# A change to a kernel

A Trainium2 kernel in raw Bass. Each change is traced through the code before it is run; then its result is given, and at the end why.

## The inputs

From the reference program:

~~~python
D_MODEL = 1024
BATCH = 1
SEQ = 256
DEPTH = 2
CHUNK = 64
HEAD_DIM = 64
BLOCK_Q = 128
EPS = 1e-6
A_HEADS = 8
A_KV_HEADS = 2
WINDOW = 128
WINDOW_CHUNKS = WINDOW // CHUNK
B_HEADS = 8
C_HEADS = 8
N_BRANCHES = 3
A_Q = A_HEADS * HEAD_DIM
A_KV = A_KV_HEADS * HEAD_DIM
B_W = B_HEADS * HEAD_DIM
C_W = C_HEADS * HEAD_DIM
IN_SIZES = (A_Q, A_KV, A_KV, B_W, B_W, B_W, B_HEADS, C_W, C_W, C_W, N_BRANCHES * D_MODEL)
IN_COLS = sum(IN_SIZES)
FORGET_OFF = A_Q + 2 * A_KV + 3 * B_W
PEER_HEADS = 8
PEER_NKEYS = 128
PEER_EXPERTS = PEER_NKEYS * PEER_NKEYS
PEER_DKEY = 128
PEER_TOPK = 16
PEER_BLOCK = 128
ADA_PARTS = 6
kernel_name = "chunk_causal_hybrid_gated_mixers_peer"
_drawn_inputs = setup_inputs
def setup_inputs(seed: int = 0) -> dict:
    key = jax.random.key(seed)
    ks = jax.random.split(key, 24)
    f32 = jnp.float32
    D, L = D_MODEL, DEPTH
    def nrm(k, shape, scale):
        return jax.random.normal(k, shape, f32) * scale
    col_scale = jnp.ones((IN_COLS,), f32).at[FORGET_OFF:FORGET_OFF + B_HEADS].set(0.1)
    return {
        'x': nrm(ks[0], (BATCH, SEQ, D), 1.0),
        'c': nrm(ks[1], (BATCH, D), 1.0),
        'w_ada': nrm(ks[2], (L, D, ADA_PARTS * D), 0.5 * D ** -0.5),
        'b_ada': nrm(ks[3], (L, ADA_PARTS * D), 0.02),
        'norm1_g': 1.0 + nrm(ks[4], (L, D), 0.02),
        'w_in': nrm(ks[5], (L, D, IN_COLS), D ** -0.5) * col_scale,
        'b_gate': nrm(ks[6], (L, N_BRANCHES, D), 0.02),
        'q_norm_a': 1.0 + nrm(ks[7], (L, HEAD_DIM), 0.02),
        'k_norm_a': 1.0 + nrm(ks[8], (L, HEAD_DIM), 0.02),
        'sinks': nrm(ks[9], (L, A_HEADS), 0.5),
        'q_norm_b': 1.0 + nrm(ks[10], (L, HEAD_DIM), 0.02),
        'k_norm_b': 1.0 + nrm(ks[11], (L, HEAD_DIM), 0.02),
        'b_forget': 2.0 + 4.0 * jax.random.uniform(ks[12], (L, B_HEADS), f32),
        'w_out_a': nrm(ks[13], (L, A_Q, D), A_Q ** -0.5),
        'w_out_b': nrm(ks[14], (L, B_W, D), B_W ** -0.5),
        'w_out_c': nrm(ks[15], (L, C_W, D), C_W ** -0.5),
        'w_out': nrm(ks[16], (L, D, D), D ** -0.5),
        'norm2_g': 1.0 + nrm(ks[17], (L, D), 0.02),
        'w_query': nrm(ks[18], (L, D, PEER_HEADS * PEER_DKEY), D ** -0.5),
        'q_norm_peer': 1.0 + nrm(ks[19], (L, PEER_DKEY), 0.02),
        'sub_keys_1': nrm(ks[20], (L, PEER_HEADS, PEER_NKEYS, PEER_DKEY // 2), (PEER_DKEY // 2) ** -0.5),
        'sub_keys_2': nrm(ks[21], (L, PEER_HEADS, PEER_NKEYS, PEER_DKEY // 2), (PEER_DKEY // 2) ** -0.5),
        'expert_u': nrm(ks[22], (L, PEER_EXPERTS, D), D ** -0.5),
        'expert_v': nrm(ks[23], (L, PEER_EXPERTS, D), 0.5),
    }
def setup_inputs(seed=0):
    import zlib
    import numpy as np
    out = dict(_drawn_inputs(seed))
    spreads = {}
    factors = {'norm1_g': 5.408,
     'b_gate': 8.0,
     'q_norm_a': 8.0,
     'k_norm_a': 8.0,
     'sinks': 7.264,
     'q_norm_b': 8.0,
     'k_norm_b': 8.0,
     'norm2_g': 3.197,
     'q_norm_peer': 3.22}
    for name, (base, spread) in spreads.items():
        noise = np.random.default_rng([zlib.crc32(name.encode()), seed]).standard_normal(out[name].shape)
        drawn = base * np.exp(spread * noise) if base else spread * noise
        out[name] = jnp.asarray(drawn.astype(out[name].dtype))
    for name, factor in factors.items():
        out[name] = (out[name] * factor).astype(out[name].dtype)
    return out
~~~

## The kernel

This version passes the check below. Parts that the changes do not touch are left out, as marked.

~~~python
import concourse.bass as bass
from concourse import mybir
from contextlib import ExitStack
DEPTH, SEQ, D = 2, 256, 1024
P = 128
KC = D // P
COLS = SEQ + 2
U_AT = (78, 24)
HD = 64
HEADS = 8
EPS = 1e-6
PEER_HEADS, TOPK, NKEYS = 8, 16, 128
# ... lines 13 to 15 left out
DENSE = N_QKV + N_GATE
N_IN = DENSE + 1
N_BR = 12
N_OUT = KC
N_QUERY = KC
N_PEER = 2 * NKEYS
# ... lines 22 to 27 stand in the diff
STEP_TOK = SEQ // STEPS
GATE_UNIT = 2.0 ** 14
T_BR = N_IN
T_OUT = T_BR + N_BR
T_QUERY = T_OUT + N_OUT
T_PEER = T_QUERY + N_QUERY
T_MIX = T_PEER + EARLY
T_DOWN = T_PEER + NKEYS
TILES = T_PEER + N_PEER
assert TILES == T_DOWN + NKEYS and STEP_TOK == 8
# ... lines 38 to 47 left out
M_MIX, M_MERGED, M_2, M_READY = KC, KC + 6, 2 * KC + 6, 3 * KC + 6
RAW = 4
SPLIT = 4
AHEAD = 3
O_BR = DENSE
O_OUT = O_BR + N_BR
O_QUERY = O_OUT + N_OUT
O_PEER = O_QUERY + N_QUERY
OUTS = O_PEER + NKEYS
# ... lines 57 to 78 left out
def trunk(nc, stream, par_dram, const_dram, mix_dram, taba_dram, keys_dram, front_dram, ada_dram, x_dram, out_dram):
    f32, f32r, u32, f16 = mybir.dt.float32, mybir.dt.float32r, mybir.dt.uint32, mybir.dt.float16
    ALU, ACT, AX = mybir.AluOpType, mybir.ActivationFunctionType, mybir.AxisListType
    ctx = ExitStack()
    with ctx:
        def sb(name, shape, dt=f32):
            return ctx.enter_context(nc.sbuf_tensor(name, shape, dt))
        def sem(name):
            return ctx.enter_context(nc.semaphore(name))
        raw = [sb(f"raw{i}", [P, 1024]) for i in range(RAW)]
        hi = [sb(f"hi{i}", [P, 1024], f32r) for i in range(SPLIT)]
        lo = [sb(f"lo{i}", [P, 1024], f32r) for i in range(SPLIT)]
# ... lines 91 to 100 stand in the diff
        par_all = sb("par_all", [P, DEPTH, NPAR])
        silu_c = sb("silu_c", [P, D])
        picks = sb("picks", [P, HEADS], f32r)
        mod = sb("mod", [P, N_ADA])
        amp = sb("amp", [P, 2, KC])
        gain = sb("gain", [P, 2])
        small = sb("small", [P, 96])
        with nc.sbuf_tensor("routes", [P, SEQ], f32r) as routes:
            pass
        pairs = sb("pairs", [P, 4, SEQ, 2], f16)
        idx1T, idx2T, gate_hi, gate_lo = (pairs[:, n, :, :] for n in range(4))
        iota = sb("iota", [P, NKEYS], f16)[:, :]
        hot_rows = sb("hot_rows", [P, 2, STEP_TOK, NKEYS], f16)
# ... lines 114 to 121 left out
        with nc.sbuf_tensor("u_skip", [P, U_AT[1], SEQ], f32), nc.sbuf_tensor("u2", [P, 2, KC, COLS], f32r) as u2:
            pass
        with nc.sbuf_tensor("u_skip1", [P, U_AT[0], SEQ], f32), nc.sbuf_tensor("u1", [P, 2, KC, COLS], f32r) as u1:
            pass
        arena = sb("arena", [P, NKEYS, SEQ])
        flat = arena[:, :, :].rearrange("p a b -> p (a b)")
# ... lines 128 to 165 left out
        assert used[0] <= NKEYS * SEQ, used
        q_square = arena[:, SCRATCH_AT - KC:SCRATCH_AT, :]
        h1 = h2 = arena[:, 42:42 + KC, :]
        rstd1, rstd2 = arena[:, 107, :], arena[:, 50, :]
# ... lines 170 to 179 left out
        ftok = arena[:, 0:8, :].rearrange("p a b -> p (a b)").rearrange("p (b c) -> p b c", b=2)
        fl = sq[0:HEADS, 5:8, :]
        f_rows = routes[:, :]
        pj = [ctx.enter_context(nc.psum_tensor(f"pj{i}", [P, 512], f32)) for i in range(2)]
        wk = ctx.enter_context(nc.psum_tensor("wk", [P, 6, 512], f32))
        wkf = wk[:, :, :].rearrange("p b c -> p (b c)")
        F_BANK = (2, 4, 3, 5)
        def y_pairs(br, i):
# ... lines 188 to 193 stand in the diff
            return wk[:, 2 + n % 2 * 2:4 + n % 2 * 2, :].rearrange("p q (t i) -> p i q t", t=4)
        c_loaded = sem("c_loaded")
        x_loaded = sem("x_loaded")
        par_loaded = sem("par_loaded")
        amp_ready = sem("amp_ready")
# ... lines 199 to 213 left out
        lo_done = sem("lo_done")
        tile_done = sem("tile_done")
        out_free = sem("out_free")
# ... lines 217 to 223 left out
        mov_ready = sem("mov_ready")
# ... lines 225 to 270 left out
        g_arg = sem("g_arg")
        g_exp = sem("g_exp")
        route_ready = sem("route_ready")
        route_tr = sem("route_tr")
        route_in = sem("route_in")
        hot_a = sem("hot_a")
# ... lines 277 to 282 stand in the diff
        act_stored = sem("act_stored")
        w_head = sem("w_head")
        w_rest = sem("w_rest")
        f_half = sem("f_half")
        f_tok = sem("f_tok")
# ... lines 288 to 293 left out
        def wait_alone(eng, s, value):
            eng.wait_ge(s, value)
            eng.sem_inc(waits_met, 1)
        block = ctx.enter_context(nc.Block())
        @block.sync
        def _(sp):
# ... lines 300 to 310 left out
            for l in range(DEPTH):
                L0 = l * TILES
                def refill(t, j):
                    sp.wait_ge(lo_done, t + 1)
                    sp.dma_start(raw[j % RAW][:, :], stream[t + RAW]).then_inc(raw_loaded[j % RAW], 16)
                def refills(first, last):
                    with sp.Fori(0, (last - first) // RAW) as i:
                        for j in range(RAW):
                            refill(L0 + i * RAW + (first + j), first + j)
# ... lines 320 to 348 left out
                def late_block(i, first, last):
                    for j in range(12):
                        k = (2, 3, 0, 1)[j // 3]
                        if j % 3 == 0 and not (last and k < 2):
                            if not (first and k >= 2):
# ... lines 354 to 356 left out
                wait_alone(sp, w_rest, l * NKEYS + (8 + 4 * LATE_SLOTS))
# ... lines 358 to 360 left out
                with sp.Fori(1, ADA_LATE // 4 - 1) as i:
# ... lines 362 to 371 left out
        def _(pool):
            for l in range(DEPTH):
                wait_alone(pool, sq_ready, 2 * KC * l + KC)
                nc.gpsimd.memset(f_rows.bitcast(f32), 0.0).then_inc(f_zero, 1)
                def squared(n, t0):
                    wait_alone(pool, out_free, l * OUTS + (t0 + 4 + 2))
# ... lines 378 to 385 left out
                                                    ALU.mult)
                    e.then_inc(prob_scaled, 1)
                squared(0, QB)
                for pair in range(4):
                    scaled(0, pair)
# ... lines 391 to 396 stand in the diff
                T0 = l * TILES + T_MIX + AHEAD
                wait_alone(pool, lo_done, T0)
                for n in range(STEPS):
                    j = n + AHEAD
                    pool.wait_ge(lo_base, l * STEPS + n + 1)
                    pool.dma_start(lo[j % SPLIT][:, :], raw[j % RAW][:, :], accum_op=ALU.add).then_inc(lo_added[n % 2], 16)
# ... lines 403 to 406 left out
        def _(act):
            def head(t, j):
                act.wait_ge(raw_loaded[j % RAW], 16 + load_count(t, j))
                act.wait_ge(tile_done, t + 1)
                nc.scalar.activation(hi[j % SPLIT][:, :], raw[j % RAW][:, :], ACT.Copy).then_inc(hi_done, 1)
# ... lines 412 to 416 left out
            for j in range(2):
                head(j, j)
            act.wait_ge(c_spread, 1)
            nc.scalar.activation(silu_c[:, :], wkf[:, 2048:3072], ACT.Copy).then_inc(c_row, 1)
            def first_norm(l, link):
# ... lines 422 to 428 left out
                for k in range(KC):
                    nc.scalar.activation(u1[:, 0, k, 0:SEQ], x[:, k, :], ACT.Copy, scale=amp[:, 0, k:k + 1])\
# ... lines 431 to 442 left out
            for l in range(DEPTH):
# ... lines 444 to 460 left out
                def u_evict(t):
                    act.wait_ge(out_free, l * OUTS + (t + 1 + 2))
                    nc.scalar.activation(projT[:, t, :], projT[:, t, :], ACT.Identity, bias=cols[:, t, 0:1]).then_inc(u_out, 1)
                def evict(t):
                    for n, t0 in enumerate((VB, VC)):
                        if t == t0 + 3:
                            at = slice(P + 512 * n, P + 512 * (n + 1))
                            act.wait_ge(v_half, 2 * l + n + 1)
                            nc.scalar.activation(vtok[:, 0, at], pj[t0 % 2][:, :], ACT.Copy).then_inc(out_free, 3)
                            act.wait_ge(tile_done, L0 + (t + 1 + SPLIT))
                            nc.scalar.activation(vtok[:, 1, at], pj[(t0 + 1) % 2][:, :], ACT.Copy).then_inc(out_free, 1)
# ... lines 472 to 475 left out
                    act.wait_ge(tile_done, L0 + (t + 1 + SPLIT))
                    if t < N_QKV:
                        nc.scalar.activation(projT[:, t, :], pj[t % 2][:, 0:SEQ], ACT.Identity,
                                             scale=HD ** -0.5 if QC <= t < QC + 4 else 1.0).then_inc(out_free, 1)
                    else:
                        n = t - N_QKV
                        nc.scalar.activation(projT[:, t, :], pj[t % 2][:, 0:SEQ], ACT.Identity,
                                             bias=par[:, PBG + n:PBG + n + 1])\
                            .then_inc(out_free, 1)
# ... lines 485 to 516 left out
                def y_head(br):
# ... lines 518 to 520 left out
                    for i in range(2):
                        at = MIX_AT[br] + 2 * i
                        nc.scalar.activation(mov_hi[:, at:at + 2, :], y_pairs(br, i), ACT.Copy).then_inc(y_hi, 1)
                def sigmoid(br):
                    act.wait_ge(out_free, l * OUTS + (N_QKV + KC * (br + 1) + 2))
# ... lines 526 to 569 left out
                def merged_heads(j):
                    act.wait_ge(br_add, l * N_BR + (2 * N_BR // 3 + j + 1))
                    at = MERGED_AT[2 * j]
                    nc.scalar.activation(mov_hi[:, at:at + 2, :], merged[:, 2 * j:2 * j + 2, :], ACT.Copy).then_inc(h_hi, 2)
# ... lines 574 to 585 left out
                for k in range(N_OUT):
                    head(L0 + (T_OUT + AHEAD + k), k + AHEAD)
                    act.wait_ge(out_free, l * OUTS + (O_OUT + 3 + k))
                    nc.scalar.activation(u2[:, 0, k, 0:SEQ], x[:, k, :], ACT.Copy, scale=amp[:, 1, k:k + 1])\
                        .then_inc(u_head, 1)
                    nc.scalar.activation(sq2[:, k, :], x[:, k, :], ACT.Square).then_inc(sq_ready, 1)
                def score_copy(h):
                    act.wait_ge(s_ready, 8 * l + h + 1)
                    bank = h % 3 * 2
                    nc.scalar.activation(
                        score.rearrange("p (b h) (n c) -> p b h n c", b=2, n=2)[:, :, h, :, :],
                        wk[:, bank:bank + 2, 0:256].rearrange("p n (b c) -> p b n c", b=2), ACT.Copy).then_inc(s_copied, 1)
                def query_out(k):
                    act.wait_ge(out_free, l * OUTS + (O_QUERY + k + 1 + 2))
# ... lines 600 to 603 left out
                for k in range(N_QUERY):
                    head(L0 + (T_QUERY + k + AHEAD), k + AHEAD)
# ... lines 606 to 613 left out
                head(L0 + (T_PEER + AHEAD), AHEAD)
                score_copy(N_QUERY - 2)
                query_out(N_QUERY - 1)
                score_copy(N_QUERY - 1)
                act.wait_ge(q_ss, l + 1)
# ... lines 619 to 633 stand in the diff
                nc.scalar.preload_act_table_set("natural_log_exp_and_others")
                act.wait_ge(q_turned, 4 * l + 4)
                link(nc.scalar.activation(q_root.rearrange("p (b r n) -> p r b n", b=2, r=2),
                                          wk[:, 4, :].rearrange("p (r b n w) -> p r b n w", r=2, b=2, n=4)[:, :, :, :, 0],
                                          ACT.Ln, bias=eps, scale=1.0 / P))
                nc.scalar.activation(q_root, q_root, ACT.Exp, scale=-0.5).then_inc(q_rr, 1)
                act.wait_ge(g_arg, l + 1)
                nc.scalar.activation(top_s, top_s, ACT.Exp).then_inc(g_exp, 1)
                nc.scalar.preload_act_table(ACT.Gelu_apprx_tanh)
                with act.Fori(EXP_AT // 4, EARLY // 4 - 1) as i:
# ... lines 644 to 650 stand in the diff
                        step_tokens(n)[:, EARLY + n:NKEYS, :, :], step_weights(n)[:, EARLY + n:NKEYS, :, :],
                        ACT.Copy).then_inc(g_free, 1)
                def activate(n):
                    act.wait_ge(tile_done, L0 + (T_MIX + n + 1 + SPLIT))
                    met = (n + 1) * STEP_TOK
                    if met < SEQ:
                        nc.scalar.activation(arena[:, EARLY + n, met:SEQ], pj[(n + 1) % 2][:, met:SEQ], ACT.Gelu_apprx_tanh)
                    nc.scalar.activation(pj[(n + 1) % 2][:, 0:met], pj[(n + 1) % 2][:, 0:met], ACT.Gelu_apprx_tanh)\
                        .then_inc(act_stored, 1)
                for n in range(STEPS):
                    head(L0 + (T_MIX + n + AHEAD), n + AHEAD)
                    nc.scalar.activation(lo[(n + AHEAD) % SPLIT][:, :], raw[(n + AHEAD) % RAW][:, :], ACT.Copy, scale=-1.0)\
# ... lines 663 to 666 left out
                def w_heads(n, s):
                    nc.scalar.activation(w_hi[:, s, :], group_of(n), ACT.Copy).then_inc(w_head, 1)
# ... lines 669 to 674 left out
                with act.Fori(0, NKEYS // 4 - 1) as i:
                    for j in range(4):
                        t = L0 + i * 4 + (T_DOWN + j)
                        head(t + AHEAD, j + AHEAD)
                        act.wait_ge(tile_done, t + SPLIT)
                        w_heads(i * 4 + (j + 3), (j + 3) % 4)
                t = L0 + TILES - 4
                head(t + AHEAD, AHEAD)
                act.wait_ge(tile_done, t + SPLIT)
                w_heads(NKEYS - 1, 3)
                for j in range(1, 4):
                    head(t + j + AHEAD, j + AHEAD)
                act.wait_ge(f_half, l + 1)
                nc.scalar.activation(ftok[:, 1, 0:512], wk[:, 4, :], ACT.Copy, scale=1.0 / GATE_UNIT).then_inc(f_tok2, 1)
                act.wait_ge(tile_done, L0 + TILES + SPLIT)
# ... lines 690 to 695 left out
        def _(dve):
# ... lines 697 to 701 left out
            def rest_of(t, j):
                dve.wait_ge(hi_done, t + 1)
                nc.vector.tensor_tensor(lo[j % SPLIT][:, :], raw[j % RAW][:, :], hi[j % SPLIT][:, :].bitcast(f32),
                                        ALU.subtract).then_inc(lo_done, 1)
# ... lines 706 to 713 left out
            dve.sem_inc(arena_free, 1)
            dve.sem_inc(x_ready, KC)
# ... lines 716 to 719 left out
            def scales(l, link):
                par = par_all[:, l, :]
                link(nc.vector.tensor_tensor(mod[:, MC1:MC1 + KC], mod[:, MC1:MC1 + KC], par[:, MC1:MC1 + KC], ALU.add))
                nc.vector.scalar_tensor_tensor(amp[:, 0, :], mod[:, MC1:MC1 + KC], 1.0, par[:, PG1:PG1 + KC],
                                               ALU.add, ALU.mult).then_inc(amp_ready, 1)
# ... lines 725 to 754 left out
            dve.sem_inc(late_used, N_TURNED)
# ... lines 756 to 760 left out
            for l in range(DEPTH):
# ... lines 762 to 772 left out
                def norm_rest(n, h, k):
                    shift = (MS1, MS2)[n] + k
                    dve.wait_ge(h_hi, l * HI_READY + ((0, HI_2)[n] + k + 1))
                    nc.vector.scalar_tensor_tensor(mov_lo[:, k, :], h[:, k, :], mod[:, shift:shift + 1],
                                                   mov_hi[:, k, :].bitcast(f32), ALU.add,
                                                   ALU.subtract).then_inc(mov_ready, 1)
                def u_scaled(t):
                    dve.wait_ge(tile_done, L0 + (t + 1 + SPLIT))
                    nc.vector.tensor_tensor(projT[:, t, :], pj[t % 2][:, 0:SEQ], rstd1, ALU.mult)
                    nc.vector.tensor_copy(cols[:, t, :], pj[t % 2][:, SEQ:COLS]).then_inc(out_free, 1)
# ... lines 783 to 846 left out
                def y_rest(br):
                    for i in range(2):
                        at = slice(MIX_AT[br] + 2 * i, MIX_AT[br] + 2 * i + 2)
                        dve.wait_ge(y_hi, 6 * l + 2 * br + i + 1)
                        nc.vector.tensor_tensor(mov_lo[:, at, :], y_pairs(br, i), mov_hi[:, at, :].bitcast(f32),
                                                ALU.subtract).then_inc(mov_ready, 1)
                if l == 0:
                    rest_of(2, 2)
                for t in range(DENSE):
# ... lines 856 to 865 left out
                    if t == NORM_A + 2:
# ... lines 867 to 869 left out
                        nc.vector.tensor_scalar(fl[:, 0, :], projT[0:HEADS, FG, :], par[0:HEADS, PBF:PBF + 1], None,
                                                ALU.add).then_inc(f_sum, 1)
# ... lines 872 to 933 left out
                def merged_rests(j):
                    at = MERGED_AT[2 * j]
                    dve.wait_ge(h_hi, l * HI_READY + (HI_MERGED + 2 * j + 2))
                    nc.vector.tensor_tensor(mov_lo[:, at:at + 2, :], merged[:, 2 * j:2 * j + 2, :],
                                            mov_hi[:, at:at + 2, :].bitcast(f32), ALU.subtract).then_inc(mov_ready, 2)
                for n in range(N_BR):
# ... lines 940 to 944 left out
                    dve.wait_ge(tile_done, L0 + (T_BR + n + 1 + SPLIT))
                    product = pj[(j + 1) % 2][:, :].rearrange("p (o s) -> p o s", o=2)
                    gate = projT[:, N_QKV + 8 * b + 2 * j:N_QKV + 8 * b + 2 * j + 2, :]
                    both = merged[:, 2 * j:2 * j + 2, :]
                    if b == 0:
                        nc.vector.tensor_tensor(both, product, gate, ALU.mult).then_inc(out_free, 1)
                        dve.wait_ge(out_free, l * OUTS + (O_BR + n + 3))
                        dve.sem_inc(br_add, 1)
                    else:
                        part_of = gated[:, j % 2, :].rearrange("p (o s) -> p o s", o=2)
                        nc.vector.tensor_tensor(part_of, product, gate, ALU.mult).then_inc(out_free, 1)
                        dve.wait_ge(out_free, l * OUTS + (O_BR + n + 3))
                        nc.vector.tensor_tensor(both, both, part_of, ALU.add).then_inc(br_add, 1)
# ... lines 958 to 965 left out
                dve.wait_ge(mov_ready, l * M_READY + M_2)
                dve.sem_inc(keys_free, 1)
# ... lines 968 to 972 left out
                def add_squares(k):
# ... lines 974 to 976 left out
                    nc.vector.tensor_tensor(sq2[:, 0, :], sq2[:, 0, :], sq2[:, k, :], ALU.add).then_inc(sq_sum, 1)
                for k in range(N_OUT):
# ... lines 979 to 981 left out
                    dve.wait_ge(tile_done, t + 1 + SPLIT)
                    nc.vector.scalar_tensor_tensor(x[:, k, :], pj[(k + 1) % 2][:, 0:SEQ], mod[:, MG1 + k:MG1 + k + 1],
                                                   x[:, k, :], ALU.mult, ALU.add).then_inc(out_free, 1)
# ... lines 985 to 991 left out
                def query_scaled(k):
                    if k == 0:
                        dve.wait_ge(rstd_ready, 2 * l + 2)
                    dve.wait_ge(tile_done, L0 + (T_QUERY + k + 1 + SPLIT))
                    nc.vector.tensor_tensor(q_square[:, k, :], pj[(k + 1) % 2][:, 0:SEQ], rstd2, ALU.mult)
                    nc.vector.tensor_tensor(cols[:, k, :], pj[(k + 1) % 2][:, SEQ:COLS], par[:, PQP:PONE + 1], ALU.mult)\
                        .then_inc(out_free, 1)
# ... lines 999 to 1022 left out
                for u in range(17):
                    halves = []
# ... lines 1025 to 1030 left out
                    if done is not None:
                        v, ts, tp_ = sel_v[:, (u - 1) % 2], top_s[:, u - 1, :], top_p[:, u - 1, :]
                        dve.wait_ge(dve_step, done)
                        add = step(nc.vector.tensor_tensor(cand.rearrange("p (a b) -> p a b", a=16),
                                                           v[:, 0, :].unsqueeze(2).to_broadcast([P, 16, 16]),
                                                           v[:, 1, :].unsqueeze(1).to_broadcast([P, 16, 16]), ALU.add))
                    first = [step(nc.vector.max(v8[:, 0:8], sc)) for sc, _, v8, _ in halves]
                    split_early(1)
                    if done is not None:
                        dve.wait_ge(dve_step, add)
                        top = step(nc.vector.max(ts[:, 0:8], cand))
                    if halves:
                        dve.wait_ge(dve_step, first[1])
# ... lines 1044 to 1121 left out
                def tokens_of(pair, n):
                    return pair[:, n * STEP_TOK:(n + 1) * STEP_TOK, :].unsqueeze(2).to_broadcast([P, STEP_TOK, NKEYS // 2, 2])
                def in_twos(hots):
                    return hots.rearrange("p t (i o) -> p t i o", o=2)
                def one_hots(n):
                    if n >= 2:
                        dve.wait_ge(hot_used, l * QUADS + 2 * n - 2)
                    numbers = iota.rearrange("p (i o) -> p i o", o=2).unsqueeze(1).to_broadcast([P, STEP_TOK, NKEYS // 2, 2])
                    columns = step(nc.vector.tensor_tensor(in_twos(hot_lo[:, n % 2, :, :]), numbers, tokens_of(idx2T, n),
# ... lines 1131 to 1133 left out
                def gated_hots(n, made):
                    dve.wait_ge(dve_step, made)
                    columns = in_twos(hot_lo[:, n % 2, :, :])
                    nc.vector.tensor_tensor(in_twos(hot_hi[:, n % 2, :, :]), columns, tokens_of(gate_hi, n), ALU.mult)
                    nc.vector.tensor_tensor(columns, columns, tokens_of(gate_lo, n), ALU.mult).then_inc(hot_a, 1)
                def times_g(n, first=0, last=None, done=g_times):
                    dve.wait_ge(hot_used, l * QUADS + (2 * n + 2))
                    groups = slice(first, EARLY + n if last is None else last)
                    a = step_tokens(n)[:, groups, :, :]
                    nc.vector.tensor_tensor(a, step_weights(n)[:, groups, :, :], a, ALU.mult).then_inc(done, 1)
                def times_act(n):
                    dve.wait_ge(act_stored, l * STEPS + (n + 1))
                    met = (n + 1) * STEP_TOK
                    g = arena[:, EARLY + n, 0:met]
                    nc.vector.tensor_tensor(g, pj[(n + 1) % 2][:, 0:met], g, ALU.mult).then_inc(out_free, 1)
                split_early(EARLY - 4 - early[0])
                wait_alone(dve, route_in, 8 * l + 8)
                for n in range(2):
                    columns = one_hots(n)
                    split_early(2)
# ... lines 1154 to 1159 stand in the diff
                    if n:
                        times_g(n - 1)
                    if 1 < n + 1 < STEPS:
                        gated_hots(n + 1, columns)
                    if n:
# ... lines 1165 to 1167 left out
                def w_rests(n, s, done):
                    dve.wait_ge(w_head, l * NKEYS + done)
                    nc.vector.tensor_tensor(w_lo[:, s, :], group_of(n), w_hi[:, s, :].bitcast(f32),
# ... lines 1171 to 1176 left out
                def down_group(i, j):
                    rest_of(L0 + i * 4 + (T_DOWN + j + AHEAD), j + AHEAD)
                    w_rests(i * 4 + (j + 3), (j + 3) % 4, i * 4 + (j + 4))
                dve.wait_ge(lo_done, L0 + T_DOWN + AHEAD)
                with dve.Fori(0, LATE_AT // 4) as i:
                    for j in range(4):
                        down_group(i, j)
                with dve.Fori(0, ADA_LATE // 4) as i:
                    for j in range(12):
                        down_group(i * 3 + (LATE_AT // 4 + j // 4), j % 4)
                        if j % 3 == 2:
                            k = j // 3
                            dve.wait_ge(late_loaded[k], l * (ADA_LATE * 4) + i * 16 + 16)
                            modulate(late_slot[k], mod[:, bass.ds(i * 4 + (MG2 + k), 1)], late_used)
                dve.wait_ge(late_used, (l + 1) * ADA_LATE + ADA_FIRST)
                link(nc.vector.tensor_tensor(mod[:, MG2:MS1], mod[:, MG2:MS1], par[:, MG2:MS1], ALU.add))
                if l + 1 < DEPTH:
                    scales(l + 1, link)
                    link(nc.vector.tensor_tensor(mod[:, MS1:MC1], mod[:, MS1:MC1], par_all[:, l + 1, MS1:MC1], ALU.add))
                    link(shift_columns(u1, MS1, link))
                with dve.Fori((LATE_AT + 3 * ADA_LATE) // 4, NKEYS // 4 - 1) as i:
# ... lines 1198 to 1206 left out
                for k in range(KC):
                    if k % 2 == 0:
                        dve.wait_ge(f_tr, 4 * l + k // 2 + 1)
                    nc.vector.scalar_tensor_tensor(
                        x[:, k, :], wk[:, F_BANK[k // 2], (k % 2) * SEQ:(k % 2 + 1) * SEQ],
                        mod[:, MG2 + k:MG2 + k + 1], x[:, k, :], ALU.mult, ALU.add).then_inc(x_ready, 1)
# ... lines 1213 to 1216 left out
                dve.sem_inc(arena_free, 1)
        @block.tensor
        def _(pe):
            def product(out, w_h, w_l, m_h, m_l, first, last):
                pe.matmul(out, w_h, m_h, start=first, stop=False)
                pe.matmul(out, w_h, m_l, start=False, stop=False)
                return pe.matmul(out, w_l, m_h, start=False, stop=last)
            def chunk(j, k):
                return hi[j % SPLIT][:, k * P:(k + 1) * P], lo[j % SPLIT][:, k * P:(k + 1) * P]
            pe.sem_inc(tile_done, SPLIT)
            pe.sem_inc(out_free, 2)
            pe.sem_inc(g_free, 2)
            pe.sem_inc(g_times, 2)
# ... lines 1230 to 1242 left out
            for l in range(DEPTH):
# ... lines 1244 to 1249 left out
                def project_u(t, j, o, bank, u, ready, between={}):
                    pe.wait_ge(lo_done, t + 1)
                    pe.wait_ge(out_free, l * OUTS + o + 1)
                    for k in range(KC):
                        if ready is not None:
                            pe.wait_ge(u_ready, ready + k + 1)
# ... lines 1256 to 1261 stand in the diff
                    pe.wait_ge(out_free, l * OUTS + o + 1)
                    for k in range(KC):
                        if chunks is not None:
                            pe.wait_ge(mov_ready, l * M_READY + (chunks + k + 1))
                        if between is not None and k == between_at:
                            between()
                        last = product(pj[bank][:, 0:SEQ], *chunk(j, k), mov_hi[:, at[k], :], mov_lo[:, at[k], :],
                                       k == 0, k == KC - 1)
                    return last
                for k in range(KC):
                    squares(0, sq, k)
                def norms(n, region, first, size):
                    for k in range(size):
                        last = pe.matmul(wkf[:, first + k * SEQ:first + (k + 1) * SEQ], blk, region[:, k, :], start=True,
# ... lines 1276 to 1281 left out
                def project_v(t, t0, between):
                    pe.wait_ge(lo_done, L0 + (t + 1))
                    wh, wl = hi[t % SPLIT], lo[t % SPLIT]
                    for b in range(2):
                        if t == t0:
                            pe.wait_ge(out_free, l * OUTS + (t0 + b + 1))
                        if b:
                            between()
                        for e in range(2):
                            k = 2 * (t - t0) + e
                            c = slice(e * 512, (e + 1) * 512)
                            last = product(pj[(t0 + b) % 2][:, :], mov_hi[:, k, b * P:(b + 1) * P],
                                           mov_lo[:, k, b * P:(b + 1) * P], wh[:, c], wl[:, c], k == 0, k == KC - 1)
# ... lines 1295 to 1360 left out
                def early_pieces(t):
# ... lines 1362 to 1389 left out
                    if t == STICK[0]:
                        pe.wait_ge(out_free, l * OUTS + (KCT + 4 + 2))
                    if t in STICK:
                        logits(STICK.index(t))
                def late_pieces(t):
# ... lines 1395 to 1399 left out
                    if t == TURN_B:
                        pe.wait_ge(out_free, l * OUTS + (VB + 4 + 2))
                    if t == VALUE_B:
                        pe.wait_ge(mov_ready, l * M_READY + (M_MIX + 2))
# ... lines 1404 to 1408 left out
                    if t == STICK[0] + 4:
                        pe.wait_ge(out_free, l * OUTS + (VC + 4 + 2))
# ... lines 1411 to 1413 left out
                for t in range(2):
                    pe.wait_ge(lo_done, L0 + t + 1)
                    pe.wait_ge(out_free, l * OUTS + t + 1)
                for k in range(KC):
                    pe.wait_ge(u_ready, 2 * KC * l + k + 1)
                    for t in range(2):
                        last = product(pj[t][:, 0:COLS], *chunk(t, k), u1[:, 0, k, :], u1[:, 1, k, :], k == 0, k == KC - 1)
                        if k == KC - 1:
                            last.then_inc(tile_done, 1)
                for t in range(2, N_U):
                    early_pieces(t)
                    project_u(L0 + t, t, t, t % 2, u1, None).then_inc(tile_done, 1)
                for t in range(N_U, DENSE):
                    early_pieces(t)
                    group = [t0 for t0 in (VB, VC) if t0 <= t < t0 + 4]
                    if group:
                        project_v(t, group[0], lambda: late_pieces(t)).then_inc(tile_done, 1)
                    else:
                        project(L0 + t, t, t, t % 2, None if t > N_U else 0, between=lambda: late_pieces(t))\
                            .then_inc(tile_done, 2 if t == DENSE - 1 else 1)
                for n in range(N_BR):
                    br, j = n // 4, n % 4
                    pe.wait_ge(mov_ready, l * M_READY + (M_MIX + 2 * br + 2))
                    pe.wait_ge(lo_done, L0 + (T_BR + n + 1))
                    pe.wait_ge(out_free, l * OUTS + (O_BR + n + 1))
# ... lines 1439 to 1442 left out
                    last.then_inc(tile_done, 1)
                for half in (range(6), range(6, KC)):
                    for t in range(2):
                        if half[0] == 0:
                            pe.wait_ge(lo_done, L0 + (T_OUT + t + 1))
                            pe.wait_ge(out_free, l * OUTS + (O_OUT + t + 1))
                        for k in half:
                            pe.wait_ge(mov_ready, l * M_READY + (M_MERGED + k + 1))
# ... lines 1451 to 1453 left out
                        if half[-1] == KC - 1:
                            last.then_inc(tile_done, 1)
                for k in range(2, N_OUT):
                    project(L0 + (T_OUT + k), k, O_OUT + k, (k + 1) % 2, None, MERGED_AT).then_inc(tile_done, 1)
# ... lines 1458 to 1475 left out
                for k in range(N_QUERY):
                    project_u(L0 + (T_QUERY + k), k, O_QUERY + k, (k + 1) % 2, u2, None if k else 2 * KC * l + KC,
                              between=key_pieces(k)).then_inc(tile_done, 1)
# ... lines 1479 to 1488 left out
                                             q_square[:, 4 * r + n, :], start=True, stop=True)
                    last.then_inc(q_ss, 1)
                def turn_sums():
                    pe.wait_ge(q_sum, l + 1)
                    for c in range(4):
# ... lines 1494 to 1508 stand in the diff
                for n, src in enumerate((idx_tok[:, 0, :], idx_tok[:, 1, :], tsf)):
# ... lines 1510 to 1516 stand in the diff
                    if half == 0:
                        pe.wait_ge(g_times, l * STEPS + i * 4 + (j + 1))
                        pe.wait_ge(g_free, l * STEPS + i * 4 + (j + 1))
                        pe.wait_ge(hot_a, l * STEPS + i * 4 + (j + 1))
                    for r in range(4):
                        out = wk[:, 2 + quad % 4, r * NKEYS:(r + 1) * NKEYS]
                        rows = hot_rows[:, j % 2, half * 4 + r, :]
                        pe.matmul(out, rows, hot_hi[:, j % 2, half * 4 + r, :], start=True, stop=False)
                        last = pe.matmul(out, rows, hot_lo[:, j % 2, half * 4 + r, :], start=False, stop=True)
                    last.then_inc(hot_used, 1)
                with pe.Fori(0, STEPS // 4) as i:
                    for j in range(4):
                        tokens(i, j, 0)
                        pe.wait_ge(lo_done, L0 + i * 4 + (T_MIX + j + 1))
                        pe.wait_ge(out_free, l * OUTS + i * 4 + (O_PEER + EARLY + j + 1))
                        for k in range(KC):
                            if k == KC // 2:
                                tokens(i, j, 1)
                            last = product(pj[(j + 1) % 2][:, 0:SEQ], *chunk(j, k), mov_hi[:, k, :], mov_lo[:, k, :],
                                           k == 0, k == KC - 1)
                        last.then_inc(tile_done, 1)
                def down(t, j, n, s, first_group=False, last_group=False):
                    pe.wait_ge(lo_done, t + 1)
                    pe.wait_ge(w_rest, l * NKEYS + n + 1)
                    vh, vl = hi[j % SPLIT], lo[j % SPLIT]
# ... lines 1542 to 1551 left out
                    last.then_inc(tile_done, 1)
# ... lines 1553 to 1577 left out
def _lay_out(np, i):
# ... lines 1579 to 1629 left out
    before = (r[:, None] < r[None]).astype(np.float32)
# ... lines 1631 to 1634 left out
    chunk = r // 64
# ... lines 1636 to 1663 left out
~~~

## The check

Each version is built for the chip and then run in the instruction-level simulator with its race detector on. The run must end, and the outputs must be finite and agree with the reference within bounds. A version can fail by a data race, a semaphore race, a deadlock, NaN or inf, wrong values, a read of memory that it has not written, or a refusal by the build. The simulator fills memory that was never written with NaN and refuses most reads of bytes that still belong to an earlier tile.

## Change 1, to the kernel above

~~~diff
--- before.py
+++ after.py
@@ -22,6 +22,7 @@
 EARLY = 96
 SCRATCH_AT = 88
 EXP_AT = 80
+WIDE = EARLY - 4
 ROUTE_AT = 84
 STEPS = NKEYS - EARLY
 QUADS = SEQ // 4
@@ -91,10 +92,11 @@
         x = sb("x", [P, KC, SEQ])
         with nc.sbuf_tensor("hot_hi_skip", [P, KC, SEQ], f32), nc.sbuf_tensor("hot_hi", [P, 2, STEP_TOK, NKEYS], f16) as hot_hi:
             pass
-        mov_hi = sb("mov_hi", [P, KC + 4, SEQ], f32r)
-        with nc.sbuf_tensor("hot_lo_skip", [P, KC, SEQ], f32), nc.sbuf_tensor("hot_lo", [P, 2, STEP_TOK, NKEYS], f16) as hot_lo:
+        with nc.sbuf_tensor("hot_lo_skip", [P, 2 * KC + 4, SEQ], f32), \
+                nc.sbuf_tensor("hot_lo", [P, 2, STEP_TOK, NKEYS], f16) as hot_lo:
             pass
-        mov_lo = sb("mov_lo", [P, KC + 4, SEQ], f32r)
+        mov = sb("mov", [P, 2, KC + 4, SEQ], f32r)
+        mov_hi, mov_lo = mov[:, 0, :, :], mov[:, 1, :, :]
         w_hi = mov_hi[:, KC:KC + 4, :]
         w_lo = mov_lo[:, KC:KC + 4, :]
         const = sb("const", [P, NCONST])
@@ -188,6 +190,9 @@
             return y_b[:, 2 * i:2 * i + 2, :] if br == 1 else wk[:, 4 + i, :].rearrange("p (k s) -> p k s", s=SEQ)
         def group_of(n):
             return arena[:, n, :] if isinstance(n, int) else arena[:, bass.ds(n, 1), :].squeeze(1)
+        def half_slots(i, j):
+            slots = arena[:, :, :].rearrange("p (g q) s -> p q g s", q=4)
+            return slots[:, j, i:i + 2, :] if isinstance(i, int) else slots[:, j, bass.ds(i, 2), :]
         def step_tokens(n):
             return arena[:, :, n * STEP_TOK:(n + 1) * STEP_TOK].rearrange("p i (q t) -> p i q t", q=2)
         def step_weights(n):
@@ -277,6 +282,9 @@
         hot_used = sem("hot_used")
         lo_base = sem("lo_base")
         lo_added = [sem("lo_added_even"), sem("lo_added_odd")]
+        halves_out = sem("halves_out")
+        halves_added = [sem(f"halves_added{i}") for i in range(4)]
+        early_act = sem("early_act")
         g_times = sem("g_times")
         g_free = sem("g_free")
         g_first = sem("g_first")
@@ -391,6 +399,11 @@
                 squared(1, KB)
                 for pair in range(4):
                     scaled(1, pair)
+                with pool.Fori(0, WIDE // 4) as i:
+                    for j in range(4):
+                        pool.wait_ge(halves_out, l * WIDE + i * 4 + (j + 1))
+                        pool.dma_start(group_of(i * 4 + j), group_of(i * 4 + (j + 4)), accum_op=ALU.add)\
+                            .then_inc(halves_added[j], 16)
                 def added(n):
                     wait_alone(pool, lo_added[n % 2], 16 * (l * (STEPS // 2) + n // 2 + 1))
                     pool.sem_inc(lo_done, 1)
@@ -619,15 +632,23 @@
                 nc.scalar.activation(q_square[:, 0:2, :], wk[:, 4, :].rearrange("p (r s) -> p r s", r=2), ACT.Copy)\
                     .then_inc(q_sum, 1)
                 nc.scalar.preload_act_table(ACT.Gelu_apprx_tanh)
-                def early_group(i, j, ahead=True):
+                def early_group(i, j, first=False):
                     t = L0 + i * 4 + (T_PEER + j)
-                    if ahead:
+                    if j or not first:
                         head(t + AHEAD, j + AHEAD)
                     act.wait_ge(tile_done, t + 1 + SPLIT)
-                    nc.scalar.activation(arena[:, bass.ds(i * 4 + j, 1), :].squeeze(1), pj[(j + 1) % 2][:, 0:SEQ],
-                                         ACT.Gelu_apprx_tanh).then_inc(out_free, 1)
+                    if not first:
+                        act.wait_ge(halves_added[j], l * (WIDE // 4 * 16) + i * 16)
+                    halves = pj[(j + 1) % 2][:, :].rearrange("p (n s) -> p n s", n=2)
+                    nc.scalar.activation(half_slots(0 if first else i, j), halves, ACT.Copy).then_inc(halves_out, 1)
+                    act.sem_inc(out_free, 1)
+                    if j == 3 and not first:
+                        early_gelu(i)
+                def early_gelu(i):
+                    four = arena[:, i * 4 - 4:i * 4, :] if isinstance(i, int) else arena[:, bass.ds(i * 4 - 4, 4), :]
+                    nc.scalar.activation(four, four, ACT.Gelu_apprx_tanh).then_inc(early_act, 1)
                 for j in range(4):
-                    early_group(l * 0, j, j >= 1)
+                    early_group(l * 0, j, True)
                 with act.Fori(1, EXP_AT // 4) as i:
                     for j in range(4):
                         early_group(i, j)
@@ -644,7 +665,13 @@
                     for j in range(4):
                         early_group(i, j)
                 for j in range(4):
-                    early_group(EARLY // 4 - 1, j)
+                    t = L0 + T_PEER + WIDE + j
+                    head(t + AHEAD, j + AHEAD)
+                    act.wait_ge(tile_done, t + 1 + SPLIT)
+                    act.wait_ge(halves_added[j], (l + 1) * (WIDE // 4 * 16))
+                    nc.scalar.activation(arena[:, WIDE + j, :], pj[(j + 1) % 2][:, 0:SEQ],
+                                         ACT.Gelu_apprx_tanh).then_inc(out_free, 1)
+                early_gelu(EARLY // 4 - 1)
                 def copy_g(n):
                     act.wait_ge(g_times, l * STEPS + (n + 3))
                     nc.scalar.activation(
@@ -1154,6 +1181,7 @@
                     gated_hots(n, columns)
                 assert early[0] == EARLY
                 dve.wait_ge(out_free, l * OUTS + (O_PEER + EARLY + 2))
+                dve.wait_ge(early_act, (l + 1) * (WIDE // 4))
                 for n in range(STEPS):
                     if 1 < n + 1 < STEPS:
                         columns = one_hots(n + 1)
@@ -1256,6 +1284,19 @@
                         if k in between:
                             between[k]()
                         last = product(pj[bank][:, 0:COLS], *chunk(j, k), u[:, 0, k, :], u[:, 1, k, :], k == 0, k == KC - 1)
+                    return last
+                def project_wide(t, j, o, bank, chunks=None, between=None):
+                    pe.wait_ge(lo_done, t + 1)
+                    pe.wait_ge(out_free, l * OUTS + o + 1)
+                    both = pj[bank][:, :].rearrange("p (n s) -> p n s", n=2)
+                    for k in range(KC):
+                        if chunks is not None:
+                            pe.wait_ge(mov_ready, l * M_READY + (chunks + k + 1))
+                        if between is not None and k == KC - 1:
+                            between()
+                        w_h, w_l = chunk(j, k)
+                        pe.matmul(both, w_h, mov[:, :, k, :], start=k == 0, stop=False)
+                        last = pe.matmul(both[:, 0, :], w_l, mov_hi[:, k, :], start=False, stop=k == KC - 1)
                     return last
                 def project(t, j, o, bank, chunks=None, at=range(KC), between=None, between_at=KC // 2):
                     pe.wait_ge(lo_done, t + 1)
@@ -1494,15 +1535,15 @@
                         pe.transpose(wk[:, 4, c * P:(c + 1) * P], q_square[:, c // 2, c % 2 * P:(c % 2 + 1) * P],
                                      ident).then_inc(q_turned, 1)
                 def early_tile(j, between=None):
-                    project(L0 + (T_PEER + j), j, O_PEER + j, (j + 1) % 2, None if j else M_2, between=between,
-                            between_at=KC - 1).then_inc(tile_done, 1)
+                    project_wide(L0 + (T_PEER + j), j, O_PEER + j, (j + 1) % 2, None if j else M_2, between)\
+                        .then_inc(tile_done, 1)
                 early_tile(0, last_scores)
                 early_tile(1)
                 early_tile(2, turn_sums)
                 early_tile(3)
                 with pe.Fori(1, ROUTE_AT // 4) as i:
                     for j in range(4):
-                        project(L0 + i * 4 + (T_PEER + j), j, i * 4 + (O_PEER + j), (j + 1) % 2).then_inc(tile_done, 1)
+                        project_wide(L0 + i * 4 + (T_PEER + j), j, i * 4 + (O_PEER + j), (j + 1) % 2).then_inc(tile_done, 1)
                 pe.wait_ge(route_ready, l + 1)
                 pe.wait_ge(s_copied, 8 * l + 8)
                 tsf = top_s.rearrange("p u k -> p (u k)")
@@ -1510,7 +1551,7 @@
                     for b in range(2):
                         pe.transpose(wk[:, 2 * n + b, 0:P], src[:, b * P:(b + 1) * P], ident).then_inc(route_tr, 1)
                 for j in range(EARLY - ROUTE_AT):
-                    project(L0 + (T_PEER + ROUTE_AT + j), j, O_PEER + ROUTE_AT + j, (j + 1) % 2).then_inc(tile_done, 1)
+                    (project_wide if ROUTE_AT + j < WIDE else project)(L0 + (T_PEER + ROUTE_AT + j), j, O_PEER + ROUTE_AT + j, (j + 1) % 2).then_inc(tile_done, 1)
                 wait_alone(pe, route_in, 8 * l + 8)
                 def tokens(i, j, half):
                     quad = 2 * j + half
~~~

### Trace

1. Hunks in order.
 - `WIDE = 92` is a new constant.
 - `mov_hi` and `mov_lo` become views of one `mov` [P, 2, 12, 256], and `hot_lo`'s skip grows to 20 rows.
 - `half_slots` gives arena slots 4i+j and 4i+4+j.
 - New semaphores: `halves_out`, four `halves_added`, `early_act`.
 - Pool gains a loop of accumulating DMAs over arena slots.
 - ACT's `early_group` copies both halves of a `pj` bank, increments `halves_out`, then does `act.sem_inc(out_free, 1)`. Gelu moves to `early_gelu` over four slots.
 - ACT's last four early tiles are written out separately.
 - DVE gains a wait on `early_act`.
 - PE gains `project_wide`, used for tiles 0 to 91 in place of `project`.

2. SBUF placement. Did the aliases move? Previously `mov_hi` took 12 × 1024 = 12288 bytes per partition and `hot_lo` skipped 8192 more, so it stood 20480 bytes past the end of `x`. The new skip is (2·8+4)·1024 = 20480. `hot_hi` stays at 8192. `mov` is 24576 bytes, the old sum. `hot_lo` takes 2·8·128·2 = 4096 bytes, exactly the four `w_lo` rows. Nothing shifts.

3. `project_wide` operands. `mov[:, :, k, :]` is 2 × 256 = 512 moving columns. `both` is 512 fp32, exactly one 2 KiB bank. The first matmul at k=0 has `start` over the whole bank. The `w_l` matmul adds into half 0 with `start=False`. Half 0 gets w_h·m_h + w_l·m_h and half 1 gets w_h·m_l, so their sum is the old product. Half 1 never sees `stop=True`; the Trainium skill's PSUM page says `last_mm` has no observable effect on hardware, and that hardware allows a synchronised read of a partial sum. On those terms the arithmetic holds.

4. Slots and the DMA chain. Group 0, j=0 writes slots 0 and 4; Pool waits `halves_out` ≥ 1 and adds slot 4 into 0. Group 1, j=0 writes slots 4 and 8 after `halves_added[0]` ≥ 16, so the DMA's read of slot 4 is over. Group 11 waits for 176. Group 22, j=3 writes 91 and 95 after 352. The last tiles wait for (l+1)·368 = 23·16 per layer before writing 92+j. Layer 1 starts from a base of 368 on each semaphore, and `halves_out` from 92. These counts agree.

5. Gelu. `early_gelu(i)` after j=3 covers slots 4i−4 to 4i−1, and all four `halves_added` waits for i DMAs have been met on ACT by then. Calls run for i = 1..22 plus 23, giving 23 per layer; DVE waits for (l+1)·23. The last four tiles' own Gelu increments `out_free` on completion. Gelu's input and output are therefore ordered.

6. Is scratch overwritten four slots earlier than before? Group 19 now writes 80 to 83, which are in `q_square`. The printed transposes of `q_square` are in `turn_sums`, inside early tile 2, and matmuls complete in order before tile 76's `tile_done`. Group 21 writes 88 to 91 after tile 84, which PE issues after `route_ready` and the transposes of `idx_tok` and `tsf`. Some of the remaining scratch users are in left-out lines; no printed line shows a conflict.

7. PSUM release. The old line was `ACT.Gelu_apprx_tanh).then_inc(out_free, 1)`: the increment was attached to the reader of `pj`. The new one is
 `nc.scalar.activation(half_slots(...), halves, ACT.Copy).then_inc(halves_out, 1)` followed by `act.sem_inc(out_free, 1)`.
 Does the second line fire after the copy has finished? The Trainium skill's PSUM page says sequencer instructions wait only for earlier instructions to be dispatched, and that an increment on a trailing nop is no completion signal. No wait on `halves_out` stands between. The kernel itself shows the other form: for b == 0, DVE does `dve.wait_ge(out_free, ...)` before `dve.sem_inc(br_add, 1)`.

8. Does another chain order PE behind the copy? Take tile 4 (j=0, bank 1), which overwrites the bank of tile 2 (j=2, bank (2+1)%2 = 1). PE waits `out_free` ≥ l·OUTS + O_PEER + 5. With the initial 2, that value needs the release for tile 2, which is the unattached increment. PE also waits `lo_done` for tile 4; its `hi` comes from `head` issued in group 0, j=1, before tile 2's copy. The `head` issued just after tile 2's copy is for tile 6, which is too late to help. `halves_out` is awaited by Pool only. So PE's `start=True` write to `pj[1]` is not ordered after ACT's read of it.

9. How far does it reach? The same holds for tile t+2 against tile t through t = 91, in both layers. In time the copy may well be over, since PE is computing tile t+1 meanwhile, but no semaphore proves it. A deadlock does not follow, because every count still arrives. The single decrement-free `out_free` total also matches the old one.

10. Weighing. Layout, slot chain, Gelu counts and wide matmul arithmetic close. The detached release of the `pj` banks is met from the first early tiles on, and leaves ACT's read and PE's next write to the same bank unordered. The forecast is a data race reported on `pj`. The remaining doubt is whether the simulator treats a bare increment on ACT as following the copy's completion.

Verdict before the run: it fails with a data race (chance of passing: 10 in 100).

### Result

The version failed with a data race.

~~~text
PsumBankConflict: PSUM bank conflict (core 0): PE WRITE(pj1) and the earlier Activation READ(pj1) both use PSUM bank 1, partitions 0-31, and nothing orders them: the earlier instruction is Activation instruction #309 and engine PE is only synchronized with Activation instructions through #306.
Prior Instruction I-2390 : ACT Activation wait:S[tile_done]>=89 out=[dt.float32@arena_set:[[32768, 128], [1024, 2], [1, 256]]] in=[dt.float32@pj1_set:[[512, 128], [1, 512]], 0, 1, 0] func=ActivationFunctionType.Copy  update:S[halves_out]++1
Current Instruction I-11196 :  PE Matmult wait:S[out_free]>=86 out=[dt.float32@pj1_set:[[512, 128], [1, 512]]] in=[dt.float32r@mov_set:[[6144, 128], [3072, 2], [1, 256]], dt.float32r@hi2_set:[[1024, 128], [1, 128]]] start_tensor_calc=True stop_tensor_calc=False tile_size=(128, 128) tile_position=(0, 0) 
~~~

## Trying a fix

Steps 7 and 8 found it: Activation #309, tile 2's copy out of `pj1` (`tile_done` >= 89), against PE's tile 4 write waiting on `out_free` >= 86. The release must follow `halves_out`; ACT waiting there keeps Pool's counts, and the one helper covers all 92 wide tiles.

~~~diff
--- before.py
+++ after.py
@@ -642,4 +642,5 @@
                     halves = pj[(j + 1) % 2][:, :].rearrange("p (n s) -> p n s", n=2)
                     nc.scalar.activation(half_slots(0 if first else i, j), halves, ACT.Copy).then_inc(halves_out, 1)
+                    act.wait_ge(halves_out, l * WIDE + i * 4 + (j + 1))
                     act.sem_inc(out_free, 1)
                     if j == 3 and not first:
~~~

The copy's completion raises `halves_out` to l·92 + 4i + j + 1, the count ACT now awaits before releasing the bank, so PE's write is ordered after the read. Only ACT raises that semaphore and the copy is issued first, so no deadlock follows. No count changes. The larger doubt is a second fault behind this one: copies now reach scratch slots four earlier, and some scratch users stand in left-out lines. Chance of passing: 77 in 100.

The patched version passed the check.

The run confirms that the self-wait on `halves_out` closes the fault; the patched version was not run on a chip. It is a cure and keeps the wide matmuls and the DMA chain, but ACT's next `head` no longer issues while the copy is in flight. The cause's "tile 2's copy" and "tile 4 write" are false: the operand `hi2` and o = 85 mark the write as tile 2's, so the copy is tile 0's.

## Why change 1 failed

The Trainium skill's PSUM page gives the rule: a sequencer instruction waits only for earlier ones to be dispatched, so a bare increment such as this `sem_inc`, with no drain and no wait on the producing instruction's completion before it, is no completion signal. Before the change `ACT.Gelu_apprx_tanh).then_inc(out_free, 1)` put the release on the reader of `pj` itself.

On a chip the same gap permits a bank collision or an overwritten read under the page's rule; not run.

The trace in hindsight. The forecast was right, by the real cause. Step 7 found the detached release, and step 8 closed the other chains.

Step 8 took tiles 2 and 4; the report is of tiles 0 and 2, the same relation. Step 10's doubt is settled: the checker does not treat the bare increment as the Copy's completion. Step 6 left other scratch users in left-out lines; the patched version keeps those slots and passed.

To carry over. When an increment that frees a PSUM bank is moved off the instruction that reads the bank, because that instruction now signals another semaphore, check that the writer of the bank is still ordered after the reader's completion: by an increment on the reader itself, by one issued only after a wait on the reader's own completion increment or an explicit drain of the reader's engine, or by any other chain that starts from that completion, such as the writer's own wait on it.
